# A change to a kernel

A Trainium2 kernel in raw Bass. Each change is traced through the code before it is run; then its result is given, and at the end why.

## The inputs

From the reference program:

~~~python
D_MODEL = 1024
BATCH = 1
SEQ = 256
DEPTH = 2
N_MIXERS = 2
N_CONV_LAYERS = (DEPTH + 1) // 2
N_ATTN_LAYERS = DEPTH // 2
D_FF = 2816
CONV_WIDTH = 3
HEAD_DIM = 64
N_HEADS = D_MODEL // HEAD_DIM
DILATION_GROUPS = ((128, 1), (512, 4), (2048, 16))
N_GROUPS = len(DILATION_GROUPS)
BLOCK = 128
N_BUCKETS = 32
MAX_EXACT = N_BUCKETS // 2
MAX_DISTANCE = 2048
RMS_EPS = 1e-6
NEG_INF = -1e30
DEPTH_2 = 1
RET_HEADS = 4
RET_DK = 128
RET_DV = D_MODEL // RET_HEADS
GDN_HEADS = 4
GDN_DK = 128
GDN_DV = D_MODEL // GDN_HEADS
CHUNK = 64
CONV_K = 4
N_GROUPS_2 = 4
EXPERTS_PER_GROUP = 4
TOP_K = 2
D_FF_EXPERT = 512
ROPE_BASE = 10000.0
NORM_EPS = 1e-6
L2_EPS = 1e-6
N_MOD = 6
RET_QK = RET_HEADS * RET_DK
RET_V = RET_HEADS * RET_DV
GDN_QK = GDN_HEADS * GDN_DK
GDN_V = GDN_HEADS * GDN_DV
IN_WIDTHS = (RET_QK, RET_QK, RET_V, RET_V, GDN_QK, GDN_QK, GDN_V, GDN_V, GDN_HEADS, GDN_HEADS, D_MODEL, D_MODEL)
D_IN = sum(IN_WIDTHS)
F32 = jnp.float32
_drawn_inputs = setup_inputs
def setup_inputs(seed=0):
    out = dict(first_inputs(seed))
    for name, value in second_inputs(seed + 1).items():
        if name != "x":
            out[name + "_2"] = value
    return out
def setup_inputs(seed=0):
    import zlib
    import numpy as np
    out = dict(_drawn_inputs(seed))
    spreads = {}
    factors = {'attn_q_gain': 7.848,
     'attn_k_gain': 7.566,
     'mod_b_2': 4.138,
     'norm_mix_w_2': 8.0,
     'gdn_a_log_2': 4.455,
     'gdn_dt_bias_2': 3.543,
     'gdn_norm_w_2': 8.0,
     'norm_ffn_w_2': 8.0,
     'b_group_2': 8.0,
     'b_router_2': 33.427}
    for name, (base, spread) in spreads.items():
        noise = np.random.default_rng([zlib.crc32(name.encode()), seed]).standard_normal(out[name].shape)
        drawn = base * np.exp(spread * noise) if base else spread * noise
        out[name] = jnp.asarray(drawn.astype(out[name].dtype))
    for name, factor in factors.items():
        out[name] = (out[name] * factor).astype(out[name].dtype)
    return out
~~~

## The kernel

This version passes the check below. Parts that the changes do not touch are left out, as marked.

~~~python
from contextlib import ExitStack
import numpy as np
import concourse.bass as bass
from concourse import mybir
F32 = mybir.dt.float32
F32R = mybir.dt.float32r
U32 = mybir.dt.uint32
ALU = mybir.AluOpType
ACT = mybir.ActivationFunctionType
AX_X = mybir.AxisListType.X
P = 128
T = 256
TT = T // P
D = 1024
KT = D // P
# ... lines 16 to 18 left out
EXPERTS, D_EXP = 16, 512
# ... lines 20 to 22 left out
HEADS, DH = 16, 64
ATT_G = 3
# ... lines 25 to 30 left out
UNIT = 2048
STAGE, GATE_ROW_AT = 94576, 86384
RAW = 6
SPLIT = 4
# ... lines 35 to 37 left out
U0 = {}
_at = 0
for _name, _n in (("ffn0", U_FFN), ("conv", U_CONV), ("conv_out", U_OUT), ("ffn1", U_FFN), ("ffn2", U_FFN),
                  ("att", U_ATT), ("att_out", U_OUT), ("ffn3", U_FFN), ("mix", U_MIX), ("mix_out", U_OUT),
                  ("moe", 3 * N_MOE)):
    U0[_name] = _at
    _at += _n
COL = {}
_at = 0
for _name, _n in (("ffn1", 16), ("mix", 16), ("ffn2", 16), ("conv", 24), ("nmix2", 8), ("nffn2", 8), ("c", 8),
                  ("qgain", 3), ("kgain", 3)):
    COL[_name] = _at
    _at += _n
ROWS_A = _at
for _name, _n in (("modb", 48), ("taps", 64)):
    COL[_name] = _at
    _at += _n
ROWS_B = _at - ROWS_A
N_COLS = _at
RQ, RK, RV, RG, GQKV, GZ, GA, GATE_A, GATE_B = 0, 512, 1024, 2048, 3072, 5120, 6144, 6152, 7176
D_IN = 8200
CHUNKS = (("rq", RQ), ("rk", RK), ("rv0", RV), ("rv1", RV + 512),
# ... lines 60 to 66 stand in the diff
ODD, EVEN = 0, 256
def build(nc, a, out):
# ... lines 69 to 77 stand in the diff
                           ("ret_ss1", 4), ("go_ss1", 4), ("ret_rms1", 1), ("go_rms1", 1)),
            "mix_vector": (("wab_lo", 1), ("gd_x", 2), ("gd_tok1", 2), ("gd_small", 17), ("gd_ldb", 1), ("gd_ss", 2), ("gd_rstd", 2), ("gd_l2", 2),
                           ("gd_gc_copy", 2), ("gd_gld", 1), ("gd_rel", 8), ("gd_mask", 2), ("gd_a", 8), ("gd_off0", 2), ("gd_vtok1", 2),
                           ("gd_off1", 2), ("gd_u_copy1", 2), ("ret_dec0", 4), ("ret_dec1", 4), ("gd_vnew", 2), ("ret_rstd0", 1),
                           ("ret_y0", 4), ("go_rstd0", 1), ("go_y0", 4), ("ret_rstd1", 1), ("ret_y1", 4), ("go_rstd1", 1), ("go_y1", 4)),
# ... lines 83 to 94 stand in the diff
                           ("first_rows", 3),
                           ("kept_lo", 2), ("rows_added0", 1), ("last_lo", 2), ("rows_added1", 1)),
# ... lines 97 to 99 left out
        AT, COUNTER = {}, {}
        for counter, steps in ORDER.items():
            done = 0
            for name, n in steps:
                AT[name], COUNTER[name] = done, counter
                done += n
        def S(name):
            name = COUNTER.get(name, name)
            if name not in sems:
                sems[name] = ctx.enter_context(nc.semaphore(name))
            return sems[name]
        def sb(name, shape, dt=F32, scope=ctx):
            return scope.enter_context(nc.sbuf_tensor(name, shape, dt))
        hi = [sb(f"hi{i}", [P, UNIT], F32R) for i in range(SPLIT)]
        raw, lo = [], []
# ... lines 115 to 121 left out
        xT_hi, xT_lo = xT[:, :, 0, :], xT[:, :, 1, :]
        with ExitStack() as sc:
            w16 = sb("w16", [P, 2 * TT * D], F32, sc)
# ... lines 125 to 127 left out
        xn = w16[:, 0:TT * D].rearrange("p (t d) -> p t d", t=TT)
        val = w16[:, TT * D:2 * TT * D].rearrange("p (k t) -> p k t", k=KT)
        ps = ctx.enter_context(nc.psum_tensor("ps", [P, 8, 512], F32))
# ... lines 131 to 162 left out
        with ExitStack() as sc:
            qT = sb("qT", [P, ATT_G, KT, T], F32, sc)
            kT = sb("kT", [P, ATT_G, KT, T], F32, sc)
            vt = sb("vt", [P, ATT_G, TT, D], F32, sc)
            with ExitStack() as s2:
                qnorm1 = sb("qnorm1", [P, TT, 512], F32, s2)
                hss = sb("hss", [P, TT * 8], F32, s2)
# ... lines 170 to 186 stand in the diff
            mod_part3 = sb("modpart3", [P, 512], F32, sc)
            mod_acc3 = sb("modacc3", [P, 4, 512], F32, sc)
# ... lines 189 to 277 left out
            before = sb("before", [P, TT, EXPERTS], F32, sc)
# ... lines 279 to 289 left out
        ident = sb("ident", [P, P])
        ones = sb("ones", [P, P])
        mirror = sb("mirror", [P, P])
# ... lines 293 to 303 left out
        def load_unit(sp, u, halves):
            if u >= RAW:
                sp.wait_ge(S("pair_used"), u - RAW + 1)
            for dst, src in halves:
                sp.dma_start(dst, src).then_inc(S(f"raw_loaded{u % RAW}"), 16)
# ... lines 309 to 316 left out
        done = set()
        def round_ahead(act, first, units=(0, 1)):
            for u in (first + i for i in units):
                round_unit(act, u)
                done.add(("a", u))
        def split_ahead(dve, first, units=(0, 1)):
            for u in (first + i for i in units):
                split_unit(dve, u)
                done.add(("s", u))
        def round_unit(act, u):
            if ("a", u) in done:
                return
            act.wait_ge(S(f"raw_loaded{u % RAW}"), 32 * (u // RAW + 1))
            if u >= SPLIT:
                act.wait_ge(S("pair_used"), u - SPLIT + 1)
            nc.scalar.activation(hi[u % SPLIT][:, :], raw[u % RAW][:, :], ACT.Copy).then_inc(S("hi_ready"), 1)
        def split_unit(dve, u):
            if ("s", u) in done:
                return
            dve.wait_ge(S("hi_ready"), u + 1)
# ... lines 337 to 342 stand in the diff
            done.add(("a", 0))
        def split_first_unit(dve, half):
            dve.wait_ge(S("hi_ready" if half else "first_hi"), 1 + (0 if half else AT["first_hi"]))
            nc.vector.tensor_tensor(lo[0][:, HALF[half]], raw[0][:, HALF[half]], hi[0][:, HALF[half]].bitcast(F32),
                                    ALU.subtract).then_inc(S("lo_ready" if half else "first_lo"), 1)
            done.add(("s", 0))
        def round_second_unit(act):
            act.wait_ge(S("raw_loaded1"), 32)
            for half in range(2):
                nc.scalar.activation(hi[1][:, HALF[half]], raw[1][:, HALF[half]], ACT.Copy).then_inc(S("hi_ready" if half else "second_hi"), 1)
            done.add(("a", 1))
        def split_second_unit(dve):
            for half in range(2):
                dve.wait_ge(S("hi_ready" if half else "second_hi"), 2 if half else AT["second_hi"] + 1)
                nc.vector.tensor_tensor(lo[1][:, HALF[half]], raw[1][:, HALF[half]], hi[1][:, HALF[half]].bitcast(F32),
                                        ALU.subtract).then_inc(S("lo_ready" if half else "second_lo"), 1)
            done.add(("s", 1))
        def pe_wait_unit(pe, u):
            pe.wait_ge(S("lo_ready"), u + 1)
        def wait_used(eng, u):
            eng.wait_ge(S("pair_used"), u + 1)
        def warm(n, bank):
            for _ in range(n):
                nc.tensor.matmul(ps[:, bank, 0:P], ones[:, :], ones[:, :], start=True, stop=True, skip_group_check=True)
# ... lines 367 to 372 left out
        def out_products(u, o_hi, o_lo, k0, first, last, order, beside=lambda: None):
# ... lines 374 to 385 left out
        def out_pair(pe, u, parts, turn_first, turn_last=False, beside=lambda: None):
# ... lines 387 to 402 left out
        def tok_products(u, half, bank, t, ready=lambda k: None, pick=every_second):
# ... lines 404 to 468 left out
        def norm_act(act, t):
            act.wait_ge(S(f"x_loaded{t}"), 16)
            nc.scalar.activation(xn[:, t, :], h[:, t, :], ACT.Square, accum_out=ssq[:, t:t + 1]).then_inc(S("norm_sq"), 1)
            act.wait_ge(S("norm_sq"), t + 1)
            nc.scalar.activation(rms[:, t:t + 1], ssq[:, t:t + 1], ACT.Sqrt, bias=eps[:, 0:1], scale=1.0 / D).then_inc(S("norm_rms"), 1)
        def halves_act(act, n, t):
            i = 2 * (n - 1) + t
            for c in range(2):
                act.wait_ge(S("h_ready" if c else "h_half"), i + 1)
                cs_ = slice(c * 512, c * 512 + 512)
                nc.scalar.activation(xn[:, t, cs_], h[:, t, cs_], ACT.Square, accum_out=ssq[:, 2 * t + c:2 * t + c + 1]).then_inc(S("norm_sq"), 1)
            act.wait_ge(S("norm_sq"), 2 + 2 * i + 2)
            act.wait_ge(S("norm_part"), i + 1)
            nc.scalar.activation(rms[:, t:t + 1], ssq[:, 2 * t + 1:2 * t + 2], ACT.Sqrt, bias=ssq_part[:, t:t + 1], scale=1.0 / D).then_inc(S("norm_rms"), 1)
# ... lines 483 to 486 left out
        def norm_dve(dve, n, t):
            dve.wait_ge(S("norm_rms"), 2 * n + t + 1)
            nc.vector.reciprocal(rstd[:, t:t + 1], rms[:, t:t + 1]).then_inc(S("norm_rstd"), 1)
            dve.wait_ge(S("norm_rstd"), 2 * n + t + 1)
            for c in range(2):
# ... lines 492 to 505 stand in the diff
            return ps[:, (4 if n == 0 else 2, 4)[t] + k // 2, (k % 2) * P:(k % 2) * P + P]
        def turned_together(n):
            return 4 if n in BY_VALUE else 2
        def turn_pe(pe, n, t):
            q = turned_together(n)
            for k in range(KT):
                if k % 4 == 0:
                    pe.wait_ge(S("norm_x"), 4 * NORM_OF[n] + 2 * t + k // 4 + 1)
                ins = nc.tensor.transpose(turn_place(n, t, k), xn[:, t, k * P:k * P + P], ident[:, :])
                if k % q == q - 1:
                    ins.then_inc(S("turned"), 1)
        def turn_act(act, n, t, scale, shift=None):
            ts, q = slice(t * P, t * P + P), turned_together(n)
            for k in range(KT):
                if k % q == 0:
                    act.wait_ge(S("turned"), TURN_AT["turned", n] + (KT * t + k) // q + 1)
                if n in BY_VALUE:
                    nc.scalar.activation(val[:, k, ts], turn_place(n, t, k), ACT.Identity, scale=scale[:, k:k + 1],
                                         bias=shift[:, k:k + 1]).then_inc(S("turned_val"), 1)
                else:
                    nc.scalar.activation(xT_hi[:, k, ts], turn_place(n, t, k), ACT.Identity, scale=scale[:, k:k + 1],
                                         bias=0.0).then_inc(S("xT_hi_act"), 1)
        def turn_dve(dve, n, t, scale=None):
            ts = slice(t * P, t * P + P)
            if n in BY_VALUE:
                for q in range(4):
                    ks = slice(2 * q, 2 * q + 2)
                    dve.wait_ge(S("turned_val"), TURN_AT["turned_val", n] + 8 * t + 2 * q + 2)
                    nc.vector.tensor_copy(xT_hi[:, ks, ts], val[:, ks, ts]).then_inc(S("xT_hi_ready"), 1)
# ... lines 535 to 538 left out
            for k in range(KT):
                if k % 2 == 0:
                    dve.wait_ge(S("xT_hi_act"), TURN_AT["xT_hi_act", n] + 8 * t + k + 2)
                nc.vector.scalar_tensor_tensor(xT_lo[:, k, ts], turn_place(n, t, k), scale[:, k:k + 1], xT_hi[:, k, ts].bitcast(F32),
                                               ALU.mult, ALU.subtract).then_inc(S("xT_ready"), 1)
        def wait_xT(pe, n, t, k):
            if n in BY_VALUE:
                if k % 2 == 0:
                    pe.wait_ge(S("xT_ready"), TURN_AT["xT_ready", n] + 4 * t + k // 2 + 1)
            else:
                pe.wait_ge(S("xT_ready"), TURN_AT["xT_ready", n] + 8 * t + k + 1)
# ... lines 550 to 553 left out
        def gated_border_dve(dve, n, gated):
# ... lines 555 to 557 left out
            part_dve(dve, NORM_OF[n], 0)
            norm_dve(dve, NORM_OF[n], 0)
# ... lines 560 to 562 left out
            part_dve(dve, NORM_OF[n], 1)
            norm_dve(dve, NORM_OF[n], 1)
            turn_dve(dve, n, 1)
        def border_dve(dve, n, add, scale=None, between=lambda: None):
            for t in range(TT):
                add(t)
                part_dve(dve, NORM_OF[n], t)
                if t == 0:
# ... lines 571 to 597 stand in the diff
                self.base, self.sums = place * N_FFN, place * (N_FFN - 1)
# ... lines 599 to 604 left out
            def after_prod(self, j):
                return self.sums + j
# ... lines 607 to 643 left out
        def ffn_act(act, f):
# ... lines 645 to 649 left out
            def first_hi():
# ... lines 651 to 690 left out
        def ffn_dve(dve, f, mod_ring=None, mod_part=None, mod_acc=None, mod_n=0):
# ... lines 692 to 712 left out
            def first_lo():
# ... lines 714 to 760 left out
        def ffn_pe(pe, f, n, turn_second, turn_first, wait_half=None, bank_free=lambda: None, between=lambda: None, beside=lambda: None):
# ... lines 762 to 806 left out
        def add_to_h(dve, last_unit, factor):
            def add(t):
                wait_acc(dve, last_unit, t)
                for n in range(2):
                    hs = h[:, t, n * 512:n * 512 + 512]
                    nc.vector.scalar_tensor_tensor(hs, ps[:, ACC[2 * t + n], :], factor, hs, ALU.mult,
                                                   ALU.add).then_inc(S("h_ready" if n else "h_half"), 1)
# ... lines 814 to 818 left out
        def mod_cols_pe(pe, n):
            def step(i):
                if i == 0:
                    pe.wait_ge(S("mod_free1"), 4 * (n + 1))
                    pe.wait_ge(S("gu_sum"), 2 * (n + 1) * (N_FFN - 1))
                for j in (2 * i, 2 * i + 1):
                    v, k = j // KT, j % KT
                    c = v * 256 + (k % 2) * P
                    last = nc.tensor.matmul(ps[:, 1, j:j + 1], mod_acc[:, k // 2, c:c + P], ones[:, 0:1],
                                            start=j == 0, stop=True, skip_group_check=True)
                if i == KT - 1:
                    last.then_inc(S("mod_turned"), 1)
# ... lines 831 to 871 left out
            def add(t):
                for c in range(2):
                    cs_ = slice(c * 512, c * 512 + 512)
                    dve.wait_ge(S("gated"), 4 * n + 2 * t + c + 1)
                    nc.vector.tensor_tensor(h[:, t, cs_], h[:, t, cs_], tmp[:, t, cs_], ALU.add).then_inc(S("h_ready" if c else "h_half"), 1)
# ... lines 877 to 887 left out
        def out_pe(pe, u0, o_hi, o_lo, ready, turn_first, then=lambda m: None, turn_last=False):
            for m in range(2):
                ready(m)
                out_unit(pe, u0 + m, o_hi, o_lo, 2 * m, m == 0)
                then(m)
            out_pair(pe, u0 + 2, [(o_hi, o_lo, 2 * m, lambda m=m: ready(m)) for m in (2, 3)], turn_first, turn_last)
        CB = [(0, 1, 6), (3, 4, 5), (6, 7, 0), (1, 2, 3)]
# ... lines 895 to 938 left out
        def conv_dve(dve):
            nc.vector.memset(vpad[:, :, 0:2], 0.0).then_inc(S("conv_pad"), 1)
            dve.wait_ge(S("conv_pad"), 1)
            def mix(i):
                wait_used(dve, U0["conv"] + 3 * i + 2)
                dve.wait_ge(S("conv_c"), i + 1)
                bank = ps[:, CB[i][2], :].rearrange("p (f t) -> p f t", f=2)
# ... lines 946 to 959 left out
                bank = ps[:, CB[i][0], :].rearrange("p (f t) -> p f t", f=2)
                nc.vector.tensor_tensor(yval[:, :, :], cacc[:, :, :], bank, ALU.mult).then_inc(S("conv_y"), 1)
# ... lines 962 to 964 left out
                nc.vector.tensor_tensor(y_lo[:, 2 * i:2 * i + 2, :], yval[:, :, :],
                                        y_hi[:, 2 * i:2 * i + 2, :].bitcast(F32), ALU.subtract).then_inc(S("conv_lo"), 1)
# ... lines 967 to 975 left out
            split_ahead(dve, U0["ffn1"])
# ... lines 977 to 990 stand in the diff
            src = a["attn_w_qkv"].rearrange("o (k p) n -> p (o k) n", p=P)
# ... lines 992 to 996 left out
            out_sp(sp, U0["att_out"], a["attn_w_out"].rearrange("o k n -> (o k) n"))
        def bias_pool(pool):
# ... lines 999 to 1001 left out
            pool.dma_start(mirror[:, :], a["mirror"]).then_inc(S("mirror_in"), 16)
            pool.wait_ge(S("bias_masked"), AT["bias_masked"] + 1)
            pool.dma_start(bias_vec.ap(), bvec[:, :]).then_inc(S("bias_out"), 16)
        def bias_pe(pe):
            pe.wait_ge(S("bias_in"), 48)
            nc.tensor.matmul(ps[0:ATT_G * HEADS, 3, 0:DIST], relb[:, :], onehot[:, :], start=True, stop=True).then_inc(S("bias_mm"), 1)
        def bias_dve(dve):
            dve.wait_ge(S("bias_mm"), 1)
# ... lines 1010 to 1023 stand in the diff
                pe.wait_ge(S("qk_norm"), q + 1)
                if q >= 2:
                    pe.wait_ge(S("qk_evac"), 2 * (q - 1))
                for pr in range(4):
                    dst = ps[:, 4 + 2 * (q % 2) + pr // 2, (pr % 2) * T:(pr % 2) * T + T]
                    for t in range(TT):
                        half = dst.rearrange("p (e t i) -> p t i e", e=2, t=TT)[:, t, :, :] if ch == 0 else dst[:, t * P:t * P + P]
                        last = nc.tensor.transpose(half, qnorm[q % 2][:, t, pr * P:pr * P + P],
                                                   ident[:, :] if ch % 6 < 2 else mirror[:, :])
                last.then_inc(S("qk_turned"), 1)
            def first_chunk():
                def ready(t, kk):
# ... lines 1036 to 1038 left out
                for t in range(TT):
                    for half in range(2):
                        if t == 0:
                            pe_wait_unit(pe, U0["att"] + half)
# ... lines 1043 to 1101 stand in the diff
                if ch >= 2:
                    pe.wait_ge(S("qkv_copy"), 2 * (ch - 1))
                for half in range(2):
                    if ch:
                        tok_unit(pe, U0["att"] + 2 * ch + half, half, (2 * (ch % 2), 2 * (ch % 2) + 1))
                    if ch == NCH - 1 and half == 0:
                        turn(ch - 2)
                        pe.wait_ge(S("qkv_copy"), 2 * NCH - 2)
                        pe.wait_ge(S("qk_evac"), 22)
                        scores(0)
                        scores(1)
# ... lines 1113 to 1123 stand in the diff
                wait_used(act, u + 1)
                g, c = ch // 6, ch % 6
# ... lines 1126 to 1128 left out
                for t in range(TT):
                    dst = stage[q % 2][:, t, :] if is_qk(ch) else vt[:, g, t, (c - 4) * 512:(c - 4) * 512 + 512]
                    nc.scalar.activation(dst, ps[:, 2 * (ch % 2) + t, :], ACT.Copy).then_inc(S("qkv_copy"), 1)
                if is_qk(ch):
# ... lines 1133 to 1137 left out
                    nc.scalar.activation(hrms[:, :], hss[:, :], ACT.Sqrt, bias=eps[:, 0:1], scale=1.0 / DH).then_inc(S("qk_rms"), 1)
            for ch in range(NCH):
                round_unit(act, U0["att"] + 2 * ch)
                round_unit(act, U0["att"] + 2 * ch + 1)
# ... lines 1142 to 1166 stand in the diff
            def norm(ch):
                q = qk_index(ch)
# ... lines 1169 to 1171 left out
                nc.vector.tensor_reduce(hss[:, :], sqr[:, :, :].rearrange("p t (h d) -> p (t h) d", d=DH), AX_X,
                                        ALU.add).then_inc(S("qk_ss"), 1)
                dve.wait_ge(S("qk_rms"), q + 1)
                nc.vector.reciprocal(hrstd[:, :], hrms[:, :]).then_inc(S("qk_rstd"), 1)
# ... lines 1176 to 1178 left out
                nc.vector.tensor_tensor(qnorm[q % 2][:, :, :].rearrange("p t (h d) -> p (t h) d", d=DH),
# ... lines 1180 to 1182 left out
            def evac(ch):
                g, c, q = ch // 6, ch % 6, qk_index(ch)
                dve.wait_ge(S("qk_turned"), q + 1)
                dst = kT if c < 2 else qT
                gain = COL["kgain" if c < 2 else "qgain"] + g
                for half in range(2):
                    k0 = 4 * (c % 2) + 2 * half
                    nc.vector.tensor_scalar(dst[:, g, k0:k0 + 2, :].rearrange("p k t -> p (k t)"), ps[:, 4 + 2 * (q % 2) + half, :],
                                            cols[:, gain:gain + 1], None, ALU.mult).then_inc(S("qk_evac"), 1)
            for ch in range(NCH):
# ... lines 1193 to 1195 left out
                    evac(ch - 3)
# ... lines 1197 to 1241 stand in the diff
         SQ, POLY, LNP, RELU, SP_, LD, GC, GL, EGC, GLD, EGL, BG, OSS, ORMS, ORSTD) = range(34)
# ... lines 1243 to 1246 left out
        def spread(x, n):
            k = x.shape[-1]
            return x.rearrange("p (k o) -> p k o", o=1).to_broadcast([P, k, n])
# ... lines 1250 to 1370 left out
        def mix_out_pe(pe, turn_first):
            def ready(m):
# ... lines 1373 to 1582 left out
        def mix_proj_act(act):
# ... lines 1584 to 1626 left out
            def post(c):
                kind = CHUNKS[c][0]
                half = int(kind[2]) if len(kind) == 3 else 0
                hs = slice(half * 512, half * 512 + 512)
# ... lines 1631 to 2052 left out
        def ret_norm_dve(dve, hp):
            hs = slice(2 * hp, 2 * hp + 2)
# ... lines 2055 to 2071 left out
        def merge(dve, hf):
            dve.wait_ge(S("sig_used"), 5 + hf)
            dve.wait_ge(S("go_y1"), AT["go_y1"] + 4)
            hs = slice(hf * 512, hf * 512 + 512)
# ... lines 2076 to 2084 left out
        H = P // 2
# ... lines 2086 to 2100 left out
        FIRST_ROUTED = U0["moe"] + 6
        UNIT_OF = {step: U0["moe"] + i for i, step in enumerate(SEQUENCE)}
        LAST_UNIT = U0["moe"] + len(SEQUENCE) - 1
# ... lines 2104 to 2106 left out
        for _n in sorted(range(1, N_POS), key=lambda n: GUU[n][3]):
# ... lines 2108 to 2115 left out
        for _n in range(1, N_POS):
# ... lines 2117 to 2134 left out
        for _n in range(1, N_POS):
# ... lines 2136 to 2146 left out
        X_AFTER, _at = {}, LAST_UNIT
        for _q, (_j, _p) in reversed(list(enumerate(XPARTS))):
            _first = min(GUU[POSITION[b]][2 * _p] for b in ROWS[_j])
            _at = max(min(_at - 2, _first - 4), FIRST_ROUTED - 2)
            X_AFTER[_q] = _at
        _at = FIRST_ROUTED - 3
        for _q, (_j, _p) in enumerate(XPARTS):
            _at = max([_at + 1, X_AFTER[_q]] + ([rows_used(_j - 4)] if _j >= 4 else []))
# ... lines 2155 to 2157 left out
        for _n in range(1, N_POS):
# ... lines 2159 to 2166 left out
        for _n, _kind, _i in SEQUENCE:
# ... lines 2168 to 2177 left out
        for _n in HEAVY:
# ... lines 2179 to 2182 left out
        for _n in range(10, KEPT):
# ... lines 2184 to 2195 left out
        for _n in sorted((n for n in range(1, N_POS) if n not in (KEPT, LAST)), key=y_due):
# ... lines 2197 to 2290 left out
            nc.gpsimd.tensor_scalar(back_last[:, :], slot_no[:, 0:T], tab_last[:, 3:4], None, ALU.is_equal).then_inc(S("back_ready"), 1)
# ... lines 2292 to 2469 left out
        def moe_dve(dve):
# ... lines 2471 to 2511 left out
            then(nc.vector.tensor_tensor(choice[:, :, :], R2("pr", 4), R2("oh2", 4), ALU.add))
# ... lines 2513 to 2518 left out
            counts = ps[:, 4, 2 * EXPERTS + 1:3 * EXPERTS]
# ... lines 2520 to 2700 left out
        def moe_pe(pe, n0, turn_second):
# ... lines 2702 to 2720 left out
            def gate_up_unit(n, i):
# ... lines 2722 to 2727 left out
                for x, b in enumerate(blocks):
                    if i == 0:
                        wait_banks(pe, "g", b)
                    for k in range(2):
# ... lines 2732 to 2735 left out
                        x_hi, x_lo, both = x_of(b, kk)
# ... lines 2737 to 2756 left out
            def down_unit(n, i):
# ... lines 2758 to 2761 left out
                for x, b in enumerate(blocks):
# ... lines 2763 to 2766 left out
                    for k in range(2):
                        f = 2 * i + k
                        for c in range(2):
                            cs_ = slice(c * 512, c * 512 + 512)
                            dst = ps[:, y_bank(b) + c, :]
                            if light(b):
                                both = e_in[(b - 2) % 4][:, f, 0:2 * H]
# ... lines 2774 to 3041 left out
    half = DK // 2
# ... lines 3043 to 3099 left out
~~~

## The check

Each version is built for the chip and then run in the instruction-level simulator with its race detector on. The run must end, and the outputs must be finite and agree with the reference within bounds. A version can fail by a data race, a semaphore race, a deadlock, NaN or inf, wrong values, a read of memory that it has not written, or a refusal by the build. The simulator fills memory that was never written with NaN and refuses most reads of bytes that still belong to an earlier tile.

## Change 1, to the kernel above

~~~diff
--- before.py
+++ after.py
@@ -60,7 +60,7 @@
           ("gz0", GZ), ("gz1", GZ + 512), ("gb0", GATE_B), ("gb1", GATE_B + 512),
           ("rg0", RG), ("rg1", RG + 512), ("ga0", GATE_A), ("ga1", GATE_A + 512))
 MOD_PAIR = {0: (0, 1), 1: (3, 4), 3: (2, 5)}
-BRIDGE_START, BRIDGE_TABLES, BRIDGE_TURN, BRIDGE_ATT, BRIDGE_HIDDEN = 8, 4, 6, 12, 6
+BRIDGE_START, BRIDGE_TABLES, BRIDGE_ATT, BRIDGE_HIDDEN = 8, 4, 12, 6
 LEVELS = 7
 YS = 4
 DIST = 512
@@ -69,9 +69,9 @@
     with ExitStack() as ctx:
         sems = {}
         ORDER = {
-            "start_pool": (("eps_set", 1), ("ones_set", 1), ("zero_set", 1), ("gd_pad", 2), ("gx_zeroed", 2), ("back_ready", 2)),
-            "start_scalar": (("first_hi", 1), ("second_hi", 1), ("cs_ready", 1)),
-            "start_vector": (("first_lo", 1), ("second_lo", 1), ("bias_masked", 1)),
+            "start_pool": (("eps_set", 1), ("ones_set", 1), ("zero_set", 1), ("att_lo", 8), ("gd_pad", 2), ("gx_zeroed", 2), ("back_ready", 2)),
+            "start_scalar": (("first_hi", 1), ("second_hi", 1), ("cs_ready", 1), ("half_hi", 2)),
+            "start_vector": (("first_lo", 1), ("second_lo", 1), ("bias_masked", 1), ("half_lo", 2)),
             "mix_scalar": (("wab_hi", 1), ("gab_sb", 1), ("gd_abs", 1), ("gd_exp", 2), ("gd_beta", 1), ("gd_tok0", 2), ("gd_sq", 2), ("gd_rms", 1), ("gd_egc", 2),
                            ("gd_decay", 2), ("gd_qkT", 4), ("gd_vtok0", 2), ("gd_at_copy", 2), ("ret_qkT", 4), ("gd_w_copy", 1),
                            ("gd_u_copy0", 2), ("gd_s_copy", 2), ("ret_ss0", 4), ("go_ss0", 4), ("ret_rms0", 1), ("go_rms0", 1),
@@ -83,12 +83,12 @@
             "mix_tensor": (("gab_T", 1), ("gab_mm", 1), ("gd_turned", 2), ("gd_gc", 1), ("gd_gb", 2), ("gd_qk_turned", 1), ("gd_vt0", 1), ("gd_kk", 2), ("gd_qk", 2),
                            ("gd_vt1", 1), ("gd_at", 2), ("ret_turned", 2), ("gd_w", 1), ("ret_score0", 2), ("gd_u", 2), ("ret_score1", 2),
                            ("gd_s", 1), ("gd_out0", 1), ("ret_out0", 1), ("gd_ws", 1), ("gd_out1", 1), ("ret_out1", 1)),
-            "landed_a": (("bias_tile0", 256), ("gathered0", 64)),
-            "landed_b": (("bias_tile1", 256), ("gathered1", 64)),
-            "landed_c": (("wab_in", 16), ("gathered2", 64)),
-            "landed_d": (("mirror_in", 16), ("gathered3", 48)),
+            "landed_a": (("bias_tile0", 128), ("gathered0", 64)),
+            "landed_b": (("bias_tile1", 128), ("gathered1", 64)),
+            "landed_c": (("bias_tile2", 128), ("gathered2", 64)),
+            "landed_d": (("bias_tile3", 128), ("gathered3", 48)),
             "landed_e": (("bias_in", 48), ("table_put", 64)),
-            "landed_f": (("x_loaded0", 16),),
+            "landed_f": (("x_loaded0", 16), ("att_hi", 8)),
             "landed_g": (("x_loaded1", 16), ("table_rest", 96)),
             "landed_h": (("first_loaded", 32), ("rows_put", 32)),
             "moe_vector": (("rw_lo", 1), ("rt_gx", 1), ("rt_sx", 1), ("chosen", 2), ("order_ready", 1), ("rank_read", 1), ("slot_ready", 1), ("info_ready", 1),
@@ -170,17 +170,18 @@
                 hrms = sb("hrms", [P, TT * 8], F32, s2)
                 hrstd = sb("hrstd", [P, TT * 8], F32, s2)
             with ExitStack() as s2:
-                probT = [sb(f"probT{t}", [P, 4 * P], F32, s2) for t in range(TT)]
+                probT_first = [sb(f"probT{e}", [P, 4 * P], F32, s2) for e in range(2)]
                 sb("probT_end", [P, 64], F32, s2)
-                bt = [sb(f"bt{i}", [P, 5, P], F32, s2) for i in range(2)]
-                prob = [[sb(f"prob{t}{i}", [P, 4 * P], F32, s2) for i in range(2)] for t in range(TT)]
-                amax = sb("amax", [P, 2 * TT], F32, s2)
-                namax = sb("namax", [P, 2 * TT], F32, s2)
+                bt = [sb(f"bt{i}", [P, 5, P], F32, s2) for i in range(4)]
+                amax = sb("amax", [P, 8], F32, s2)
+                namax = sb("namax", [P, 8], F32, s2)
                 asum = sb("asum", [P, TT, HEADS], F32, s2)
-                arec = sb("arec", [P, TT, HEADS], F32, s2)
+                arec = sb("arec", [P, TT * P], F32, s2)
+                att_val = [sb(f"att_val{i}", [P, T], F32, s2) for i in range(2)]
         part = [w16[:, i * 1024:i * 1024 + 1024].rearrange("p (t n) -> p t n", t=TT) for i in range(4)]
         stage, sqr, qnorm = part[0:2], part[2], [part[3], qnorm1]
-        att_o = xn
+        prob = [[w16[:, (2 * i + e) * 512:(2 * i + e) * 512 + 512] for i in range(3)] for e in range(2)]
+        probT = [[probT_first[e][:, :], w16[:, (6 + e) * 512:(6 + e) * 512 + 512]] for e in range(2)]
         with ExitStack() as sc:
             FM3 = ffn_memory(sc, "ffn3")
             mod_raw3 = [sb(f"modraw3{i}", [P, 4, 512], F32, sc) for i in range(2)]
@@ -337,6 +338,20 @@
             nc.vector.tensor_tensor(lo[u % RAW][:, :], raw[u % RAW][:, :], hi[u % SPLIT][:, :].bitcast(F32),
                                     ALU.subtract).then_inc(S("lo_ready"), 1)
         HALF = slice(0, UNIT // 2), slice(UNIT // 2, UNIT)
+        def round_half(act, u, half, nth):
+            if half == 0:
+                act.wait_ge(S(f"raw_loaded{u % RAW}"), 32 * (u // RAW + 1))
+                act.wait_ge(S("pair_used"), u - SPLIT + 1)
+            nc.scalar.activation(hi[u % SPLIT][:, HALF[half]], raw[u % RAW][:, HALF[half]], ACT.Copy).then_inc(S("hi_ready" if half else "half_hi"), 1)
+            done.add(("a", u))
+        def split_half(dve, u, half, nth):
+            dve.wait_ge(S("half_hi"), AT["half_hi"] + nth + 1)
+            if half:
+                dve.wait_ge(S("hi_ready"), u + 1)
+                dve.wait_ge(S("half_lo"), AT["half_lo"] + nth + 1)
+            nc.vector.tensor_tensor(lo[u % RAW][:, HALF[half]], raw[u % RAW][:, HALF[half]], hi[u % SPLIT][:, HALF[half]].bitcast(F32),
+                                    ALU.subtract).then_inc(S("lo_ready" if half else "half_lo"), 1)
+            done.add(("s", u))
         def round_first_unit(act, half):
             act.wait_ge(S("raw_loaded0" if half else "first_loaded"), 32)
             nc.scalar.activation(hi[0][:, HALF[half]], raw[0][:, HALF[half]], ACT.Copy).then_inc(S("hi_ready" if half else "first_hi"), 1)
@@ -492,14 +507,14 @@
                 cs_ = slice(c * 512, c * 512 + 512)
                 nc.vector.tensor_scalar(xn[:, t, cs_], h[:, t, cs_], rstd[:, t:t + 1], None, ALU.mult).then_inc(S("norm_x"), 1)
         NORM_OF = {0: 0, 1: 1, 2: 2, 3: 3, 4: 4, 6: 5, 7: 6, 8: 7}
-        WHOLE, BY_VALUE = 5, (7, 8)
-        TURN_AT, TURN_STEPS = {}, (("turned", KT, 2 * TT, 4 * TT), ("turned_val", KT, TT * KT, 0), ("xT_hi_ready", KT // 2, 4 * TT, 0),
-                                   ("xT_hi_act", 0, 0, TT * KT), ("xT_ready", KT // 2, 4 * TT, TT * KT))
-        for _name, _whole, _val, _fine in TURN_STEPS:
+        BY_VALUE = (7, 8)
+        TURN_AT, TURN_STEPS = {}, (("turned", 2 * TT, 4 * TT), ("turned_val", TT * KT, 0), ("xT_hi_ready", 4 * TT, 0),
+                                   ("xT_hi_act", 0, TT * KT), ("xT_ready", 4 * TT, TT * KT))
+        for _name, _val, _fine in TURN_STEPS:
             _at = 0
-            for _n in range(9):
+            for _n in NORM_OF:
                 TURN_AT[_name, _n] = _at
-                _at += _whole if _n == WHOLE else _val if _n in BY_VALUE else _fine
+                _at += _val if _n in BY_VALUE else _fine
         def turn_place(n, t, k):
             if n in BY_VALUE:
                 return ps[:, (2, 6)[t] + k // 4, (k % 4) * P:(k % 4) * P + P]
@@ -571,27 +586,8 @@
                     between()
                 norm_dve(dve, NORM_OF[n], t)
                 turn_dve(dve, n, t, scale)
-        def whole_turn_pe(pe, src, ready, counts):
-            for t in range(TT):
-                pe.wait_ge(S(ready), counts[t])
-                for k in range(KT):
-                    ins = nc.tensor.transpose(ps[:, k // 2, (k % 2) * T:(k % 2) * T + T].rearrange("p (i t) -> p t i", t=TT)[:, t, :],
-                                              src[:, t, k * P:k * P + P], ident[:, :])
-                    if t == TT - 1:
-                        ins.then_inc(S("turned"), 1)
-        def whole_turn_act(act):
-            for k in range(KT):
-                act.wait_ge(S("turned"), TURN_AT["turned", WHOLE] + 2 * (k // 2) + 2)
-                nc.scalar.activation(val[:, k, :], ps[:, k // 2, (k % 2) * T:(k % 2) * T + T], ACT.Copy).then_inc(S("turned_val"), 1)
-        def whole_turn_dve(dve):
-            for k in range(0, KT, 2):
-                dve.wait_ge(S("turned_val"), TURN_AT["turned_val", WHOLE] + k + 2)
-                nc.vector.tensor_copy(xT_hi[:, k:k + 2, :], val[:, k:k + 2, :]).then_inc(S("xT_hi_ready"), 1)
-                dve.wait_ge(S("xT_hi_ready"), TURN_AT["xT_hi_ready", WHOLE] + k // 2 + 1)
-                nc.vector.tensor_tensor(xT_lo[:, k:k + 2, :], val[:, k:k + 2, :], xT_hi[:, k:k + 2, :].bitcast(F32),
-                                        ALU.subtract).then_inc(S("xT_ready"), 1)
-        def wait_whole(pe, k):
-            pe.wait_ge(S("xT_ready"), TURN_AT["xT_ready", WHOLE] + k // 2 + 1)
+        def wait_heads(pe, m):
+            pe.wait_ge(S("att_lo"), AT["att_lo"] + 2 * m + 2)
         class Ffn:
             def __init__(self, stage, place, mem, after, mod=None):
                 self.stage, self.u0, self.mem, self.mod, self.after = stage, U0[stage], mem, mod, U0[after]
@@ -977,14 +973,14 @@
         NCH = 6 * ATT_G
         def is_qk(ch):
             return ch % 6 < 4
-        SUM_BANK = 1
         CHUNK_OF = (2, 3, 0, 1, 4, 5)
-        def log_bank(s):
-            return 0 if s % 2 else 4
+        LOG_BANK = ((4, 0), (5, 1))
+        def step(s):
+            return 2 * (s // 4) + s % 2, s // 2 % 2, s % 2
         def key_blocks(t):
             same = [(g, t) for g in range(ATT_G)]
             return [(0, 0)] + same if t else same + [(0, 1)]
-        AHEAD = (4, 10)
+        HALF_ROUND, HALF_SPLIT = (2, 4, 6, 8), (4, 6, 8, 10)
         def qk_index(ch):
             return 4 * (ch // 6) + min(ch % 6, 4)
         def att_sp(sp):
@@ -1010,14 +1006,21 @@
             dve.wait_ge(S("bias_in"), 48)
             nc.vector.tensor_tensor(bvec[:, :], ps[0:ATT_G * HEADS, 3, 0:DIST], bmask[:, :], ALU.add).then_inc(S("bias_masked"), 1)
         def att_pool(pool):
+            def low(pr):
+                pool.wait_ge(S("att_hi"), AT["att_hi"] + pr + 1)
+                nc.gpsimd.tensor_tensor(xT_lo[:, pr, :], att_val[pr % 2][:, :], xT_hi[:, pr, :].bitcast(F32), ALU.subtract).then_inc(S("att_lo"), 1)
             pool.wait_ge(S("bias_out"), 16)
             for hd in range(HEADS):
-                if hd >= 2:
-                    pool.wait_ge(S("att_logit"), 2 * (hd - 1))
+                if hd >= 4:
+                    pool.wait_ge(S("att_logit"), 4 * (hd // 2 - 2) + 3 + hd % 2)
                 same = bass.AP(bias_vec, hd * DIST + EVEN, [[1, P], [HEADS * DIST, ATT_G], [1, P]])
                 other = bass.AP(bias_vec, hd * DIST + ODD, [[1, P], [1, TT], [1, P]])
-                pool.dma_start(bt[hd % 2][:, 1:4, :], same).then_inc(S(f"bias_tile{hd % 2}"), 16)
-                pool.dma_start(bt[hd % 2][:, 0:5:4, :], other).then_inc(S(f"bias_tile{hd % 2}"), 16)
+                pool.dma_start(bt[hd % 4][:, 1:4, :], same).then_inc(S(f"bias_tile{hd % 4}"), 16)
+                pool.dma_start(bt[hd % 4][:, 0:5:4, :], other).then_inc(S(f"bias_tile{hd % 4}"), 16)
+                if hd % 2 and hd // 2 >= 4:
+                    low(hd // 2 - 4)
+            for pr in range(4, KT):
+                low(pr)
         def att_pe(pe, n, turn_second, turn_first):
             def turn(ch):
                 q = qk_index(ch)
@@ -1043,59 +1046,58 @@
                         last = tok_products(U0["att"] + half, half, t, t, lambda kk: ready(t, kk), lambda x, k, t: x[:, k, t * P:t * P + P])
                         if t:
                             last.then_inc(S("pair_used"), 1)
-            PT, O = {0: 5, 1: 3}, {0: 6, 1: 7}
-            def scores(s):
-                hd, t = s // 2, s % 2
-                r, pr = (hd % 2) * DH, hd // 2
-                if s >= 2:
-                    pe.wait_ge(S("att_logit"), s - 1)
+            PT, O = (6, 7), (2, 3)
+            def scores(p):
+                pr, t = p // 2, p % 2
+                if p >= 2:
+                    pe.wait_ge(S("att_logit"), 2 * p - 2)
+                near = (0, 2) if t else (0, 4)
+                for g in range(ATT_G):
+                    for e in range(2):
+                        r = e * DH
+                        bank = ps[:, LOG_BANK[t][e], :].rearrange("p (c k) -> p c k", c=4)
+                        if g == 0:
+                            out, keys = bank[:, near[0]:near[1]:1 if t else 3, :], kT[r:r + DH, 0, pr, :].rearrange("p (b k) -> p b k", b=2)
+                        else:
+                            out, keys = bank[:, g + t, :], kT[r:r + DH, g, pr, t * P:t * P + P]
+                        ins = nc.tensor.matmul(out, qT[r:r + DH, g, pr, t * P:t * P + P], keys, start=True, stop=True, skip_group_check=True)
+                        if g == ATT_G - 1:
+                            ins.then_inc(S("att_score"), 1)
+            def turn_probs(p):
+                for e in range(2):
+                    pe.wait_ge(S("att_exp"), 2 * p + e + 1)
+                    if p:
+                        pe.wait_ge(S(f"att_probT{e}"), p)
+                    for c in range(4):
+                        last = nc.tensor.transpose(ps[:, PT[e], c * P:c * P + P], prob[e][p % 3][:, c * P:c * P + P], mirror[:, :])
+                    last.then_inc(S("att_turned"), 1)
+            def values(p):
+                pr, t = p // 2, p % 2
+                if t == 0 and pr >= 2:
+                    pe.wait_ge(S("att_out"), pr - 1)
+                for e in range(2):
+                    pe.wait_ge(S(f"att_probT{e}"), p + 1)
+                both = asum[:, t, 2 * pr:2 * pr + 2].rearrange("p (h o) -> p h o", o=1).to_broadcast([P, 2, DH])
+                nc.tensor.transpose(ps[:, O[pr % 2], T + t * P:T + t * P + P], both, mirror[:, :])
                 for c, (g, b) in enumerate(key_blocks(t)):
-                    last = nc.tensor.matmul(ps[:, log_bank(s), c * P:c * P + P], qT[r:r + DH, g, pr, t * P:t * P + P],
-                                            kT[r:r + DH, g, pr, b * P:b * P + P], start=True, stop=True, skip_group_check=True)
-                last.then_inc(S("att_score"), 1)
-            def turn_probs(s):
-                t = s % 2
-                pe.wait_ge(S("att_exp"), s + 1)
-                if s >= 2:
-                    pe.wait_ge(S(f"att_probT{t}"), s // 2)
-                for c in range(4):
-                    last = nc.tensor.transpose(ps[:, PT[t], c * P:c * P + P], prob[t][s // 2 % 2][:, c * P:c * P + P], mirror[:, :])
-                last.then_inc(S("att_turned"), 1)
-            def values(s):
-                hd, t = s // 2, s % 2
-                pe.wait_ge(S(f"att_probT{t}"), hd + 1)
-                if hd == 8 and t == 0:
-                    pe.wait_ge(S("att_half"), 1)
-                for c, (g, b) in enumerate(key_blocks(t)):
-                    last = nc.tensor.matmul(ps[:, O[t], (hd % 8) * DH:(hd % 8) * DH + DH], probT[t][:, c * P:c * P + P],
-                                            vt[:, g, b, hd * DH:hd * DH + DH], start=c == 0, stop=c == 3, skip_group_check=True)
-                last.then_inc(S("att_value"), 1)
-            def sums(hf):
-                pe.wait_ge(S("att_exp"), HEADS if hf == 0 else 2 * HEADS)
-                if hf:
-                    pe.wait_ge(S("att_rec"), 1)
-                for t in range(TT):
-                    last = nc.tensor.matmul(ps[:, SUM_BANK, t * 8:t * 8 + 8], mirror[:, :], asum[:, t, hf * 8:hf * 8 + 8],
-                                            start=True, stop=True, skip_group_check=True)
-                last.then_inc(S("att_sums"), 1)
+                    for e in range(2):
+                        hd = 2 * pr + e
+                        last = nc.tensor.matmul(ps[e * DH:e * DH + DH, O[pr % 2], t * P:t * P + P], vt[:, g, b, hd * DH:hd * DH + DH],
+                                                probT[e][p % 2][:, c * P:c * P + P], start=c == 0, stop=c == 3, skip_group_check=True)
+                        if c == 3:
+                            last.then_inc(S("att_value"), 1)
             def rest():
                 for p in range(HEADS):
-                    if p + 1 < HEADS:
-                        if p == 1:
-                            pe.wait_ge(S("qk_evac"), 24)
-                        scores(2 * p + 2)
-                        scores(2 * p + 3)
-                    turn_probs(2 * p)
+                    if p + 2 < HEADS:
+                        scores(p + 2)
                     if p == 0:
+                        pe.wait_ge(S("qk_evac"), 24)
+                    turn_probs(p)
+                    if p == 1:
                         pe.wait_ge(S("qkv_copy"), 2 * NCH)
-                    turn_probs(2 * p + 1)
                     if p:
-                        if p == HEADS // 2:
-                            sums(0)
-                        values(2 * p - 2)
-                        values(2 * p - 1)
-                values(2 * HEADS - 2)
-                values(2 * HEADS - 1)
+                        values(p - 1)
+                values(HEADS - 1)
             pe.wait_ge(S("mirror_in"), 16)
             first_chunk()
             for ch in range(NCH):
@@ -1113,11 +1115,7 @@
                 if 2 <= ch < NCH - 1 and is_qk(ch - 2):
                     turn(ch - 2)
             rest()
-            sums(1)
-            warm(BRIDGE_TURN, 3)
-            whole_turn_pe(pe, att_o, "att_half", (2, 2))
-            warm(BRIDGE_TURN, 7)
-            out_pe(pe, U0["att_out"], xT_hi, xT_lo, lambda m: wait_whole(pe, 2 * m), turn_first)
+            out_pe(pe, U0["att_out"], xT_hi, xT_lo, lambda m: wait_heads(pe, m), turn_first)
         def att_act(act, n):
             def post(ch):
                 u = U0["att"] + 2 * ch
@@ -1142,25 +1140,31 @@
                 if ch:
                     post(ch - 1)
             def exp(s):
-                hd, t = s // 2, s % 2
-                x = prob[t][hd % 2][:, :]
+                hd, t, e = step(s)
+                x = prob[e][s // 2 % 3]
                 act.wait_ge(S("att_nmax"), s + 1)
-                nc.scalar.activation(x, x, ACT.Exp, bias=namax[:, s % 4:s % 4 + 1],
+                nc.scalar.activation(x, x, ACT.Exp, bias=namax[:, s % 8:s % 8 + 1],
                                      accum_out=asum[:, t, hd:hd + 1]).then_inc(S("att_exp"), 1)
-            exp(0)
-            exp(1)
+            def high(pr):
+                act.wait_ge(S("att_out"), pr + 1)
+                nc.scalar.activation(xT_hi[:, pr, :], att_val[pr % 2][:, :], ACT.Copy).then_inc(S("att_hi"), 1)
+            for s in range(4):
+                exp(s)
             post(NCH - 1)
             for p in range(HEADS):
-                if p + 1 < HEADS:
-                    exp(2 * p + 2)
-                    exp(2 * p + 3)
                 act.wait_ge(S("att_turned"), 2 * p + 1)
-                if p:
-                    act.wait_ge(S("att_value"), 2 * p - 1)
-                nc.scalar.activation(probT[0][:, :], ps[:, 5, :], ACT.Copy).then_inc(S("att_probT0"), 1)
-                if p in AHEAD:
-                    round_ahead(act, U0["att_out"], (AHEAD.index(p),))
-            whole_turn_act(act)
+                if p >= 2:
+                    act.wait_ge(S("att_value"), 2 * p - 2)
+                nc.scalar.activation(probT[0][p % 2], ps[:, 6, :], ACT.Copy).then_inc(S("att_probT0"), 1)
+                if p + 2 < HEADS:
+                    exp(2 * p + 4)
+                    exp(2 * p + 5)
+                if p >= 3 and p % 2:
+                    high((p - 3) // 2)
+                if p in HALF_ROUND:
+                    i = HALF_ROUND.index(p)
+                    round_half(act, U0["att_out"] + i // 2, i % 2, i // 2)
+            high(KT - 1)
             out_act(act, U0["att_out"])
             round_ahead(act, U0["ffn3"])
         def att_dve(dve, n):
@@ -1197,45 +1201,44 @@
                 if ch >= 1 and is_qk(ch - 1):
                     norm(ch - 1)
             def logits(s):
-                hd, t = s // 2, s % 2
+                hd, t, e = step(s)
                 dve.wait_ge(S("att_score"), s + 1)
-                dve.wait_ge(S(f"bias_tile{hd % 2}"), 32 * (hd // 2 + 1))
-                if s >= 4:
-                    dve.wait_ge(S("att_turned"), s - 3)
-                bias = bt[hd % 2][:, :, :].rearrange("p b j -> p (b j)")[:, (1 - t) * P:(5 - t) * P]
-                nc.vector.tensor_tensor_reduce(prob[t][hd % 2][:, :], ps[:, log_bank(s), :], bias,
-                                               1.0, -3.0e38, ALU.add, ALU.max, amax[:, s % 4:s % 4 + 1]).then_inc(S("att_logit"), 1)
+                dve.wait_ge(S(f"bias_tile{hd % 4}"), 32 * (hd // 4 + 1))
+                if s >= 6:
+                    dve.wait_ge(S("att_turned"), s - 5)
+                bias = bt[hd % 4][:, :, :].rearrange("p b j -> p (b j)")[:, (1 - t) * P:(5 - t) * P]
+                nc.vector.tensor_tensor_reduce(prob[e][s // 2 % 3], ps[:, LOG_BANK[t][e], :], bias,
+                                               1.0, -3.0e38, ALU.add, ALU.max, amax[:, s % 8:s % 8 + 1]).then_inc(S("att_logit"), 1)
                 dve.wait_ge(S("att_logit"), s + 1)
-                nc.vector.tensor_scalar(namax[:, s % 4:s % 4 + 1], amax[:, s % 4:s % 4 + 1], -1.0, None, ALU.mult).then_inc(S("att_nmax"), 1)
-            def half_out(hf):
-                dve.wait_ge(S("att_value"), 16 * (hf + 1))
-                hs = slice(8 * hf, 8 * hf + 8)
-                dve.wait_ge(S("att_sums"), hf + 1)
-                bank = ps[:, SUM_BANK, 0:TT * 8].rearrange("p (t h) -> p t h", t=TT)
-                nc.vector.reciprocal(arec[:, :, hs], bank).then_inc(S("att_rec"), 1)
-                dve.wait_ge(S("att_rec"), hf + 1)
-                for t in range(TT):
-                    ins = nc.vector.tensor_tensor(att_o[:, t, hf * 512:hf * 512 + 512].rearrange("p (h d) -> p h d", d=DH),
-                                                  ps[:, 6 + t, :].rearrange("p (h d) -> p h d", d=DH),
-                                                  arec[:, t, hs].rearrange("p (h o) -> p h o", o=1).to_broadcast([P, 8, DH]), ALU.mult)
-                ins.then_inc(S("att_half"), 1)
+                nc.vector.tensor_scalar(namax[:, s % 8:s % 8 + 1], amax[:, s % 8:s % 8 + 1], -1.0, None, ALU.mult).then_inc(S("att_nmax"), 1)
+            def heads_out(pr):
+                dve.wait_ge(S("att_value"), 4 * pr + 4)
+                if pr >= 2:
+                    dve.wait_ge(S("att_lo"), AT["att_lo"] + pr - 1)
+                bank = ps[:, 2 + pr % 2, :].rearrange("p (x t i) -> p x t i", x=2, t=TT)
+                nc.vector.reciprocal(arec[:, :], ps[:, 2 + pr % 2, T:2 * T]).then_inc(S("att_rec"), 1)
+                dve.wait_ge(S("att_rec"), pr + 1)
+                nc.vector.tensor_tensor(att_val[pr % 2][:, :].rearrange("p (i t) -> p t i", t=TT), bank[:, 0, :, :],
+                                        arec[:, :].rearrange("p (t i) -> p t i", t=TT), ALU.mult).then_inc(S("att_out"), 1)
             logits(0)
+            logits(1)
             evac(NCH - 3)
-            logits(1)
+            logits(2)
+            logits(3)
             for p in range(HEADS):
-                if p + 1 < HEADS:
-                    logits(2 * p + 2)
-                    logits(2 * p + 3)
-                if p == HEADS // 2:
-                    half_out(0)
+                if p + 2 < HEADS:
+                    logits(2 * p + 4)
+                    logits(2 * p + 5)
                 dve.wait_ge(S("att_turned"), 2 * p + 2)
-                if p:
-                    dve.wait_ge(S("att_value"), 2 * p)
-                nc.vector.tensor_copy(probT[1][:, :], ps[:, 3, :]).then_inc(S("att_probT1"), 1)
-                if p in AHEAD:
-                    split_ahead(dve, U0["att_out"], (AHEAD.index(p),))
-            half_out(1)
-            whole_turn_dve(dve)
+                if p >= 2:
+                    dve.wait_ge(S("att_value"), 2 * p - 2)
+                nc.vector.tensor_copy(probT[1][p % 2], ps[:, 7, :]).then_inc(S("att_probT1"), 1)
+                if p >= 3 and p % 2:
+                    heads_out((p - 3) // 2)
+                if p in HALF_SPLIT:
+                    i = HALF_SPLIT.index(p)
+                    split_half(dve, U0["att_out"] + i // 2, i % 2, i // 2)
+            heads_out(KT - 1)
             out_dve(dve, U0["att_out"])
             split_ahead(dve, U0["ffn3"])
         (RSS, RRMS, RRSTD, QSS0, QSS1, QRMS0, QRMS1, QRSTD0, QRSTD1, BETA, ALOG, DTB, EA, GX, GABS, GEXP, DEN, REC, SFR,
~~~

### Trace

1. Inventory, in diff order.
- `BRIDGE_TURN` goes.
- `ORDER`: `att_lo` 8 in `start_pool`, `half_hi` and `half_lo` 2 each, `bias_tile0..3` 128 each, `att_hi` 8 behind `x_loaded0`; `wab_in` and `mirror_in` leave the groups.
- Memory: four `bt`, `amax`/`namax` 8 wide, `arec` 256 wide, `att_val`; `prob` and the second `probT` move into `w16`.
- `round_half`/`split_half` are new.
- `TURN_AT` loses `WHOLE`; the whole turn becomes `wait_heads`.
- Attention goes by head pairs: log banks 4,0 and 5,1, turn banks 6,7, output banks 2,3.
- `att_pool` gains `low`, `att_act` gains `high`, `att_dve` gains `heads_out`.

2. Space. Old second scope after `probT_end`: 5120+8192+16+16+128+128 = 13600 bytes. New: 10240+32+32+128+1024+2048 = 13504. No growth.

3. `w16` aliasing. `prob[e][0]` covers `stage[0]`, `prob[e][1]` covers `stage[1]`, `prob[e][2]` covers `sqr`, and `probT[e][1]` covers `qnorm[0]`. Can `logits(0)` overwrite a live stage? It waits `att_score` 1. PE issues that after `turn(15)`, which waited `qk_norm` 12, so every norm has ended. `probT[0][1]` is written at p=1 after `att_turned` 3, behind all `qnorm` transposes on PE. `probT_first` covers `qnorm1`, last read by `turn(15)`, also earlier on PE.

4. Scores. t=0 has `near` (0,4) with step 3, columns 0 and 3, for key blocks 0 and 1; g=1,2 go to 1,2. `key_blocks(0)` gives (0,0),(1,0),(2,0),(0,1): equal. t=1 gives columns 0,1 and then 2,3: equal. Heads e=0 and e=1 are different row tiles; the PSUM page says such tiles must not write one bank together. `LOG_BANK` gives 4 and 0, or 5 and 1, so they are apart.

5. Start of scores. Chunk 17 accumulates in banks 2,3; `qkv_copy` 34 frees 0,1; `qk_evac` 22 frees 4,5 (q=10). `turn(15)` has q=11 in banks 6,7, and `turn_probs(0)` stands after `qk_evac` 24. Values into 2,3 stand after `qkv_copy` 36. `scores(2)` precedes `qk_evac` 24 but uses pr=1, while q=11 writes k-tiles 4 to 7.

6. Slot waits. `scores(p)` waits `att_logit` 2p-2, so both logits of p-2 are read. `logits(s)` waits `att_turned` s-5, the turn of s-6, matching three `prob` slots; that turn implies exp s-6, enough for eight `namax` slots. The `probT` writer waits `att_value` 2p-2, exactly `values(p-2)`. `turn_probs(p)` waits for p copies of each bank.

7. Values. The transpose of `asum` puts head 2pr on rows 0–63 and 2pr+1 on rows 64–127, at columns 256+128t. Does its flag, or a `start`, destroy an open sum? Each t finishes its four products before the next transpose. e=0 and e=1 are in different quadrants, which the PSUM page makes independent zero regions. Clearing removes bits, not the data of t=0. PE completes in order, so `att_value` also covers the transpose.

8. Layout. Queries are turned by `mirror`, and `turn_probs` and the sum transpose undo it. The parity layout (token 2i+t) is restored by `"p (i t) -> p t i"` on `att_val`, as the removed whole turn had it. Row e*64+d equals feature row of k-tile pr. The multiply takes one PSUM input and SBUF `arec`, legal for VectorE. `low` uses only SBUF operands on GPSIMD.

9. Output slots. `values` for pr≥2 waits `att_out` pr-1, the freeing of its bank by pr-2. `heads_out(pr)` waits `att_lo` pr-1, which implies `high(pr-2)` and `low(pr-2)`, so `att_val` is free. `arec` is one buffer: multiply(6) and reciprocal(7) are adjacent, with no wait between them that covers multiply(6). That is write-after-read on VectorE; the VectorE page has the next operation start only once the pipe is empty, and warns only of read-after-write. The following read waits `att_rec`. It stays a small risk, depending on how the detector treats one engine's queue.

10. Pool order and deadlock. hd=4 waits `att_logit` 3, s=2, the last use of `bt[0]`; hd=9 waits 12, s=11, correct. `low(0)` stands after hd=9 and holds back hd=10, needed by `logits(20)` at DVE p=8. `low(0)` needs `heads_out(0)`, DVE p=3, and `high(0)`, ACT p=3. `heads_out(2)` at p=7 waits `att_lo` 1, met by then. `heads_out(3)` at p=9 waits `low(1)`, after hd=11, which needs `att_logit` 16, DVE p=5. `heads_out(4)` at p=11 needs hd=13, 20, p=7. `heads_out(5)` at p=13 needs hd=15, 24, p=9. After the loop, `low(4)` to `low(7)` run freely. No cycle.

11. Loop at p=15: no logits; ACT copies after `att_turned` 31 and `att_value` 28; PE runs `values(14)` then `values(15)`. `heads_out(6)` waits `att_value` 28 and `heads_out(7)` 32. Both are reached.

12. Half units. ACT rounds unit 0 at p=2,4 and unit 1 at p=6,8; DVE splits at 4,6 and 8,10. Second halves raise `hi_ready` and `lo_ready` once per unit, `lo_ready` after waiting the first half's `half_lo`. `pair_used` u-3 frees `hi[u % 4]`, and PE has already passed those att units. Counts continue unbroken.

13. Output projection. `wait_heads(m)` wants 2m+2, k-tiles 2m and 2m+1: right. `out_unit(0)` may run while DVE reads banks 2 and 3. `ACC` is left out. The old code let unit 0 start after `wait_whole(pe, 0)` while ACT could still read banks 1 to 3, so a passing version keeps early accumulation off 2 and 3. Log and turn banks are drained before `values(15)`. `xT` is overwritten only after `att_value` 4, behind all projections.

14. Semaphore groups. `att_hi` follows `x_loaded0`, which ACT itself waited on. `bias_tile` slots total 4×32 = 128. `TURN_AT` drops exactly the removed increments. Program order of `gd_pad` and `cs_ready`, any other wait on `att_half`, and use of `AT["wab_in"]` are in lines left out.

15. `bt[2]` and `bt[3]` load early, behind `bias_out` only, over bytes once used later for `prob`. What lives there before attention is left out, so this stays open.

16. Weighing: no printed line fails. The riskiest new access is DVE reading banks 2/3 beside PE, closed by `pe.wait_ge(S("att_out"), pr - 1)`. Remaining doubt lies in the early `bt` loads and `arec` reuse, both data races if real. The forecast is a pass.

Verdict before the run: it passes the check (chance of passing: 77 in 100).

### Result

The version was refused by the build.

~~~text
AssertionError: matmul: the stationary operand (lhsT) lowers to [[32, 128], [1, 2], [0, 64]], which must be a [K, M] pattern with exactly one free dimension (got 3 dims including the partition dim); slice or rearrange lhsT so its free dims merge (the compiler back end: "RHS AP can only have one free dimension")
  line 3026, in _: att_pe(pe, 4, turn(4, 1), turn(6, 0))
  line 1117, in att_pe: rest()
  line 1099, in rest: values(p - 1)
  line 1081, in values: nc.tensor.transpose(ps[:, O[pr % 2], T + t * P:T + t * P + P], both, mirror[:, :])
~~~

## Trying a fix

The message refuses the stationary operand of the transpose in `values`. `both` slices two columns of `asum`, whose row holds TT × HEADS = 32 elements, and spreads each over DH = 64. That lowers to `[[32, 128], [1, 2], [0, 64]]`: partitions, heads, repeats. Steps 1 and 0 cannot merge, so two free dimensions remain where one is allowed. The change's line `both = asum[...]...to_broadcast([P, 2, DH])`, passed as the input of `nc.tensor.transpose`, set it off. A repair must still put each head's sum on its own 64 output rows, turned back by `mirror`. One product per head does so: its stationary pattern is `[[32, 128], [0, 64]]`. A copied-out broadcast would need another buffer. The other printed attention products have stationary slices with one free dimension.

~~~diff
--- before.py
+++ after.py
@@ -1078,6 +1078,9 @@
                 for e in range(2):
                     pe.wait_ge(S(f"att_probT{e}"), p + 1)
-                both = asum[:, t, 2 * pr:2 * pr + 2].rearrange("p (h o) -> p h o", o=1).to_broadcast([P, 2, DH])
-                nc.tensor.transpose(ps[:, O[pr % 2], T + t * P:T + t * P + P], both, mirror[:, :])
+                for e in range(2):
+                    hd = 2 * pr + e
+                    nc.tensor.matmul(ps[e * DH:e * DH + DH, O[pr % 2], T + t * P:T + t * P + P],
+                                     asum[:, t, hd:hd + 1].to_broadcast([P, DH]), mirror[:, :],
+                                     start=True, stop=True, skip_group_check=True)
                 for c, (g, b) in enumerate(key_blocks(t)):
                     for e in range(2):
~~~

Each stationary operand now has one free dimension of 64, and the two products write rows 0 to 63 and 64 to 127 of the same columns. They precede the value products of that `t`, so no open sum loses its bits, and `att_value` still follows them on the queue. No count or space changes. The new risk is a step of zero in a stationary operand; `arec` reuse and the early `bt` loads remain. A pass is the likelier outcome. Chance of passing: 77 in 100.

The patched version failed with a data race.

~~~text
RaceCondition: Single-core race (core 0)
WRITE(arec) without proper synchronization with prior op READ(arec) which is DVE instruction #757, but this WRITE is only synchronized with DVE instructions through #756.
Prior Instruction I-5866 : DVE TensorTensor wait:S[att_rec]>=7 out=[dt.float32@att_val0_set:[[256, 128], [1, 2], [2, 128]]] in=[dt.float32@ps_set+1024:[[4096, 128], [1, 256]], dt.float32@arec_set:[[256, 128], [1, 256]]] op=AluOpType.mult  update:S[att_out]++1
Current Instruction I-5869 : DVE Reciprocal wait:S[start_pool]>=9 out=[dt.float32@arec_set:[[256, 128], [1, 256]]] in=[dt.float32@ps_set+1792:[[4096, 128], [1, 256]]]  update:S[att_rec]++1
~~~

### A second try, on top of the first

The run shows that the first fault is gone: the build accepts the per-head products. Another one that it hid now shows, the `arec` reuse that trace step 9 left as a risk. The prior READ is the multiply of `heads_out(6)`, which waits `att_rec` 7. The WRITE is the reciprocal of `heads_out(7)`: `start_pool` 9 is `AT["att_lo"]` 3 plus `pr - 1` = 6. Both run in succession after the last `probT1` copy at p=15. The reciprocal is ordered only through DVE #756, and the multiply is #757; nothing waits for its end. The change's single `arec` with the `nc.vector.reciprocal(arec[:, :], ...)` line set it off. The repair needs a wait on `att_out`, which that multiply raises. Stated for every `pr` above 0, it leaves no pair to chance.

~~~diff
--- before.py
+++ after.py
@@ -1220,4 +1220,6 @@
                     dve.wait_ge(S("att_lo"), AT["att_lo"] + pr - 1)
                 bank = ps[:, 2 + pr % 2, :].rearrange("p (x t i) -> p x t i", x=2, t=TT)
+                if pr:
+                    dve.wait_ge(S("att_out"), pr)
                 nc.vector.reciprocal(arec[:, :], ps[:, 2 + pr % 2, T:2 * T]).then_inc(S("att_rec"), 1)
                 dve.wait_ge(S("att_rec"), pr + 1)
~~~

Before `heads_out(pr)` exactly `pr` multiplies have been issued, each raising `att_out` once, so the wait for `pr` covers the multiply of `pr - 1` and cannot deadlock. No increment or space is added. The race appeared at the last head pair, so nearly all of attention has already run clean. What may still be hidden lies after it: the output projection, and later tiles laid over `bt`, `att_val` or `w16`, whose waits are partly in left-out lines. Chance of passing: 82 in 100.

The patched version passed the check.

The runs confirm that the build accepts one product per head and that the wait closes the reported race; the patched version was not run on a chip. Both hunks cure, and the change loses nothing. The second try's "nothing waits for its end" is false: `high(6)` waits for `att_out` 7; no wait before the reciprocal covers it.

## Why change 1 failed

The rule that decides the refusal comes from the message: a stationary operand is `[K, M]` with exactly one free dimension. The outer dimension, of step 1 and count 2, does not merge over the inner one, of step 0 and count 64. Before the change, `mirror[:, :]` was the stationary operand of `sums` and a plain slice of `asum` moved. The broadcast was made of `arec`, for VectorE.

The second rule is that a buffer may be rewritten by VectorE only behind a wait or an explicit drain that covers its last read, on one engine too. The old `half_out` wrote disjoint columns `hs` of `arec`, so its two halves shared no bytes.

On a chip. The build refuses this version, so no program exists and nothing reaches a chip.

The trace in hindsight. Step 7 went wrong. It took "The transpose of `asum` puts head 2pr on rows 0–63 and 2pr+1 on rows 64–127" as settled and asked only about flags and zero regions. The shape `[P, 2, DH]` of the new stationary operand was never written out as steps and counts. Step 8 checked operands for VectorE and GPSIMD but none for TensorE.

Step 9 found the write-after-read on `arec` and the right pairs, 6 and 7, but left it as a small risk. The run of the first try reported it as a data race. Its reading of the VectorE page was also too strong: that page adds that a next operation which is not held starts before the pipe is empty. A step further would have set pairs 6 and 7 against the earlier ones. There two `probT1` copies stand between two calls of `heads_out`. The second waits for a turn that PE issues only after the first copy has ended, and that copy follows the earlier multiply on VectorE. No copy stands between the last two calls. Step 16's "no printed line fails" falls with steps 7 and 9.

To carry over. When a change feeds a broadcast or rearranged slice to a matmul or transpose as the stationary operand, write out its [step, count] pairs and check that the free dimensions merge into one. When it reuses one buffer in a loop, look for the wait that covers the last read, above all at calls after the loop, where the waits between are gone.
